# A change to a kernel

A Trainium2 kernel in Tile. Each change is traced through the code before it is run; then its result is given, and at the end why.

## The inputs

From the reference program:

~~~python
D_MODEL = 1024
BATCH = 1
SEQ = 512
DEPTH = 2
DEC_BATCH = 8
DEC_SEQ = 8
PAST_LEN = 4096
PAGE_SIZE = 128
N_POOL_LAYERS = (DEPTH + 1) // 2
N_GDN_LAYERS = DEPTH // 2
POOL_WINDOWS = (2, 4, 8, 16)
N_POOL_GROUPS = len(POOL_WINDOWS)
POOL_GROUP_DIM = D_MODEL // N_POOL_GROUPS
POOL_BUF = max(POOL_WINDOWS) - 1
GDN_K_HEADS = 8
GDN_V_HEADS = 16
GDN_HEAD_K = 128
GDN_HEAD_V = 128
GDN_QK_DIM = GDN_K_HEADS * GDN_HEAD_K
GDN_V_DIM = GDN_V_HEADS * GDN_HEAD_V
GDN_CONV_DIM = 2 * GDN_QK_DIM + GDN_V_DIM
GDN_IN_DIM = GDN_CONV_DIM + GDN_V_DIM + 2 * GDN_V_HEADS
CONV_WIDTH = 4
CHUNK = 64
D_FF = -(-8 * D_MODEL // (3 * 256)) * 256
EPS = 1e-6
kernel_name = 'hybrid_pool_gdn_decoder_step'
_drawn_inputs = setup_inputs
def setup_inputs(seed: int = 0) -> dict:
    key = jax.random.key(seed)
    ks = jax.random.split(key, 20)
    f32 = jnp.float32
    nrm = lambda k, s: jax.random.normal(k, s, f32)
    dt = jnp.exp(jax.random.uniform(ks[13], (N_GDN_LAYERS, GDN_V_HEADS), f32,
                                    jnp.log(0.001), jnp.log(0.1)))
    return {
        'x_prompt': nrm(ks[0], (BATCH, SEQ, D_MODEL)),
        'x_sample': nrm(ks[1], (DEC_BATCH, DEC_SEQ, D_MODEL)),
        'state_pool': nrm(ks[2], (N_POOL_LAYERS, DEC_BATCH, POOL_BUF, D_MODEL)),
        'state_gdn_conv': nrm(ks[3], (N_GDN_LAYERS, DEC_BATCH, CONV_WIDTH - 1, GDN_CONV_DIM)),
        'state_gdn_rec': 0.1 * nrm(ks[4], (N_GDN_LAYERS, DEC_BATCH, GDN_V_HEADS, GDN_HEAD_K, GDN_HEAD_V)),
        'norm_mix_pre': 1.0 + 0.05 * nrm(ks[5], (DEPTH, D_MODEL)),
        'norm_mix_post': 1.0 + 0.05 * nrm(ks[6], (DEPTH, D_MODEL)),
        'norm_ffn_pre': 1.0 + 0.05 * nrm(ks[7], (DEPTH, D_MODEL)),
        'norm_ffn_post': 1.0 + 0.05 * nrm(ks[8], (DEPTH, D_MODEL)),
        'pool_w': nrm(ks[9], (N_POOL_LAYERS, N_POOL_GROUPS, POOL_GROUP_DIM, POOL_GROUP_DIM)) * POOL_GROUP_DIM ** -0.5,
        'pool_scale': 1.0 + 0.1 * nrm(ks[10], (N_POOL_LAYERS, D_MODEL)),
        'gdn_w_in': nrm(ks[11], (N_GDN_LAYERS, D_MODEL, GDN_IN_DIM)) * D_MODEL ** -0.5,
        'gdn_conv_w': nrm(ks[12], (N_GDN_LAYERS, CONV_WIDTH, GDN_CONV_DIM)) * CONV_WIDTH ** -0.5,
        'gdn_a_log': jnp.log(jax.random.uniform(ks[14], (N_GDN_LAYERS, GDN_V_HEADS), f32, 1.0, 16.0)),
        'gdn_dt_bias': dt + jnp.log(-jnp.expm1(-dt)),
        'gdn_o_norm': 1.0 + 0.05 * nrm(ks[15], (N_GDN_LAYERS, GDN_HEAD_V)),
        'gdn_w_out': nrm(ks[16], (N_GDN_LAYERS, GDN_V_DIM, D_MODEL)) * GDN_V_DIM ** -0.5,
        'ffn_w_in': nrm(ks[17], (DEPTH, D_MODEL, 2 * D_FF)) * D_MODEL ** -0.5,
        'ffn_w_out': nrm(ks[18], (DEPTH, D_FF, D_MODEL)) * D_FF ** -0.5,
    }
def setup_inputs(seed=0):
    import zlib
    import numpy as np
    out = dict(_drawn_inputs(seed))
    spreads = {}
    factors = {}
    for name, (base, spread) in spreads.items():
        noise = np.random.default_rng([zlib.crc32(name.encode()), seed]).standard_normal(out[name].shape)
        drawn = base * np.exp(spread * noise) if base else spread * noise
        out[name] = __import__('jax').numpy.asarray(drawn.astype(out[name].dtype))
    for name, factor in factors.items():
        out[name] = (out[name] * factor).astype(out[name].dtype)
    return out
~~~

## The kernel

This version passes the check below. Parts that the changes do not touch are left out, as marked.

~~~python
import collections
import heapq
import random
from contextlib import ExitStack
import concourse.bass as bass
import concourse.tile as tile
from concourse import mybir
from concourse.masks import make_identity
from concourse._compat import with_exitstack
F32 = mybir.dt.float32
F32R = mybir.dt.float32r
I32 = mybir.dt.int32
# ... lines 13 to 17 left out
P = 128
D = 1024
NC = D // P
# ... lines 21 to 23 left out
SMP = NB * NT
T = SEQ + SMP
Half = collections.namedtuple("Half", "i o n")
HALVES = (Half(0, 0, 256), Half(1, 256, 320))
EVEN = (Half(0, 0, 288), Half(1, 288, 288))
EV = 288
KQ = NC // 2
# ... lines 31 to 37 left out
KH = 8
VH = 16
# ... lines 40 to 42 left out
SPANS = SEQ // P
SP1 = SPANS + 1
# ... lines 45 to 51 left out
class Plan:
    LAT = {"PE": 55.0, "ACT": 36.0, "DVE": 36.0, "POOL": 70.0, "SP": 60.0}
    ENGINES = ("PE", "ACT", "DVE", "POOL", "SP")
# ... lines 55 to 66 left out
        self.gone, self.ends, self.home, self.after = set(), set(), {}, {}
# ... lines 68 to 94 left out
    def region(ap):
# ... lines 96 to 98 left out
        if ap.space == DRAM:
            lo = ap.offset
            hi = lo + sum(s * (c - 1) for s, c in dims) + 1
            return lo, hi, 1
# ... lines 103 to 123 left out
    @staticmethod
    def rows(ap):
        n = list(ap.ap)[0][1]
        return 32 if n <= 32 else 64 if n <= 64 else 128
    def cost(self, eng, method, out, ins, k):
        n = self.size(out)
# ... lines 130 to 136 stand in the diff
            if ins[0].dtype != F32:
                t = 0.4375 * n + 6.5
            elif method == "transpose":
                t = max(n / 1.2 + 2, 62.0)
            else:
                t = 2 * (n / 1.2 + 4.5)
# ... lines 143 to 147 left out
        if eng == "ACT":
            extra = 93 * sum(self.is_ap(k.get(w)) for w in ("scale", "bias")) + (100 if "accum_out" in k else 0)
            t = 0.833 * max(n, 16) + (170 if ps else 205) + extra
            return t - 102, t
        if eng == "POOL":
            if method in ("memset", "tensor_copy"):
                t = 0.85 * n + (100 if method == "memset" else 183)
            elif method == "affine_select":
# ... lines 156 to 172 left out
    def put(self, method, calls, a, k):
# ... lines 174 to 180 left out
        for x in ins + outs:
            if x.space == PSUM:
                self.holds.setdefault(x.tensor.name, set()).add(i)
# ... lines 184 to 231 left out
    def finish(self):
# ... lines 233 to 240 left out
        for i in range(n - 1, -1, -1):
            e = ops[i][7]
            hold, done = ops[i][1][e]
# ... lines 244 to 275 left out
    def backward(self, order, times):
        ops, succ = self.ops, self.succ
        n = len(ops)
        eng, start, span, hold, then = [None] * n, [0.0] * n, [0.0] * n, [0.0] * n, {}
        for (i, e), (t, end) in zip(reversed(order), reversed(times)):
# ... lines 281 to 297 left out
        for _ in range(n):
# ... lines 299 to 304 left out
            for j in ops[i][4]:
                if eng[j] == e == "PE":
                    by = hold[j]
                else:
                    by = self.LAT[e] + (ops[j][1]["SP"][1] if eng[j] == "SP" else span[j])
# ... lines 310 to 314 left out
    def forward(self, rank):
# ... lines 316 to 322 left out
        mode, dma = {}, 0.0
# ... lines 324 to 375 left out
        while todo:
# ... lines 377 to 399 left out
            if e == "POOL":
# ... lines 401 to 410 left out
            elif e == "DVE" and port["POOL"] > t + 300:
# ... lines 412 to 416 left out
            hold, done = ops[i][1][e]
            m = ops[i][5]
            if m and m != mode.get(e):
                if e in mode:
                    change = self.TURN[e][abs(m - mode[e]) > 500]
                    hold, done = hold + change, done + change
                mode[e] = m
            if e == "PE":
                note(t, ops[i][6])
                done += hold * (fast - 1)
                hold *= fast
            taken[i] = True
            todo -= 1
            if e == "DVE" and ops[i][8] or e == "POOL" and ops[i][9] != "memset":
                other = port["POOL" if e == "DVE" else "DVE"]
                late = max(other - 130.0 - t, 0.0)
                hold, done = hold + late, done + late
                if e == "DVE" or ops[i][9] == "tensor_tensor":
                    port[e] = t + done
# ... lines 436 to 443 stand in the diff
                still[name] -= 1
                quiet[name] = max(quiet.get(name, 0.0), end)
            for j in succ[i]:
                at = t + hold if ops[j][7] == e == "PE" else end + self.LAT[ops[j][7]]
                when[j] = max(when[j], at)
# ... lines 449 to 473 left out
):
    nc = tc.nc
    plan = Plan(tc)
    PE, ACT, DVE, POOL, SP = (plan.engine(**{name: real}) for name, real in (
        ("PE", nc.tensor), ("ACT", nc.scalar), ("DVE", nc.vector), ("POOL", nc.gpsimd), ("SP", nc.sync)))
    EITHER = plan.engine(DVE=nc.vector, POOL=nc.gpsimd)
    mult, add, sub = ALU.mult, ALU.add, ALU.subtract
    def pool(name, bufs=1, space=None, stack=ctx):
        kw = {} if space is None else {"space": space}
        return stack.enter_context(tc.tile_pool(name=name, bufs=bufs, **kw))
    cst = pool("cst")
    hp = pool("hp")
    dp = pool("dp", space=DRAM)
    epsd = cst.tile([P, 2], F32, name="epsd")
    POOL.memset(epsd[:, 0:1], EPS)
    POOL.memset(epsd[:, 1:2], P * EPS)
    eps_c = epsd[:, 0:1]
    epsq_c = epsd[:, 1:2]
    warm = cst.tile([P, 1], F32, name="warm")
    ACT.activation(warm, eps_c, AF.Sqrt)
    ident = cst.tile([P, P], F32, name="ident")
    make_identity(nc, ident)
    ones = cst.tile([P, P], F32, name="ones")
    POOL.memset(ones, 1.0)
    t_le = cst.tile([P, P], F32, name="t_le")
    POOL.affine_select(t_le, ones, [[1, P]], ALU.is_ge, 0.0, base=0, channel_multiplier=-1)
    rcnt = cst.tile([P, 16], F32, name="rcnt")
    for t in range(16):
        POOL.memset(rcnt[:, t:t + 1], 1.0 / (t + 1))
    plan.start()
    plan.idle = ones
    seqm2 = cst.tile([P, NB], F32, name="seqm2")
    for h in range(2):
        sm = seqm2[h * SMP:(h + 1) * SMP]
        POOL.affine_select(sm, ones[:SMP, :NB], [[-NT, NB]], ALU.is_ge, 0.0, base=0, channel_multiplier=1)
        POOL.affine_select(sm, sm, [[NT, NB]], ALU.is_ge, 0.0, base=NT - 1, channel_multiplier=-1)
    seqm = seqm2[:SMP]
    prm = cst.tile([P, 73], F32, name="prm")
    cwt = cst.tile([P, P], F32, name="cwt")
# ... lines 513 to 519 left out
    og_d = dp.tile([VH, P, T], F32, name="og_d")
    z_d = dp.tile([VH, P, T], F32, name="z_d")
    gc_d = dp.tile([VH, SEQ], F32, name="gc_d")
    y_d = [dp.tile([NC, P, h.n], F32, name="y_d%d" % h.o) for h in HALVES]
    sp = pool("gsmp")
    bet = sp.tile([P, SP1, VH], F32, name="bet")
    gH = sp.tile([SMP, VH], F32R, name="gH")
    gL = sp.tile([SMP, VH], F32R, name="gL")
    ngs = sp.tile([P, SPANS, VH], F32, name="ngs")
    gce = sp.tile([P, SP1, VH], F32, name="gce")
# ... lines 530 to 535 stand in the diff
    nk = sp.tile([P, SP1, KH], F32, name="nk")
    psp = pool("psum", space=PSUM)
    RING = {"A": (0, 1, 2), "B": (3, 4, 5), "n0": (6,), "n1": (7,),
            "s": (0, 1, 2), "m": (3, 4), "k": (6, 5), "x": (7,), "e": (0, 1, 2, 5), "g": (6,)}
    turns = dict.fromkeys(RING, 0)
    def bank(tag, shape=(P, 512)):
        i = RING[tag][turns[tag] % len(RING[tag])]
        turns[tag] += 1
        idle = psp.tile([P, 512], F32, name="ps_w", tag="b%d" % i, bufs=1)
        t = psp.tile(list(shape), F32, name="ps_" + tag, tag="b%d" % i, bufs=1)
        plan.bank(i, idle, t)
        return t
# ... lines 548 to 555 stand in the diff
        DVE.tensor_tensor(s_le.rearrange("p (b t) -> p b t", b=NB),
                          t_le[:SMP, :SMP].rearrange("p (b t) -> p b t", b=NB),
                          seqm.unsqueeze(2).to_broadcast([SMP, NB, NT]), op=mult)
        DVE.tensor_tensor(s_gt.rearrange("p (b t) -> p b t", b=NB),
                          t_gt[:SMP, :SMP].rearrange("p (b t) -> p b t", b=NB),
                          seqm.unsqueeze(2).to_broadcast([SMP, NB, NT]), op=mult)
        DVE.tensor_copy(s_le2[:, SMP:], s_le)
        DVE.tensor_copy(s_gt2[:, SMP:], s_gt)
        s_gt_r = cst.tile([SMP, P], F32R, name="s_gt_r")
        DVE.tensor_copy(s_gt_r, s_gt2)
        s_in = cst.tile([P, SMP], F32, name="s_in")
        for h in range(2):
            q = slice(h * SMP, (h + 1) * SMP)
            DVE.tensor_tensor(s_in[q].rearrange("p (b t) -> p b t", b=NB), t_le[q, q].rearrange("p (b t) -> p b t", b=NB),
                              seqm2[q].unsqueeze(2).to_broadcast([SMP, NB, NT]), op=mult)
        s_st = cst.tile([P, SMP], F32, name="s_st")
        for h in range(2):
            q = slice(h * SMP, (h + 1) * SMP)
            DVE.tensor_tensor(s_st[q], s_in[q], ident[q, q], op=sub)
        eye2 = cst.tile([P, 32, 16], F32, name="eye2")
        par = cst.tile([P, 1], F32, name="par")
        for q in range(4):
            POOL.affine_select(par[32 * q:32 * q + 32], ones[:32, 0:1], [[0, 1]], ALU.is_ge, 0.0,
                               base=-16, channel_multiplier=1)
        eyo = tmp.tile([P, 32, 16], F32, name="eyo", tag="nacc1", bufs=1)
        POOL.memset(eye2, 0.0)
        POOL.memset(eyo, 0.0)
        POOL.affine_select(eye2, eye2, [[1, 32], [-2, 16]], ALU.not_equal, 1.0, base=0, channel_multiplier=0)
# ... lines 584 to 590 stand in the diff
        def __init__(self, stack, raw, bufs):
            self.p = pool("wp", stack=stack)
            self.raw, self.bufs = raw, bufs
        def load(self, src, row, col, nk, n=P, eng=EITHER):
            raw = self.p.tile([P, 8, P], F32, name="wraw", tag="wraw", bufs=self.raw)[:, :nk, :n]
            SP.dma_start(raw, src[row:row + nk * P, col:col + n].rearrange("(k p) m -> p k m", p=P))
            return self.split(raw, eng)
        def split(self, raw, eng=EITHER):
            _, nk, n = raw.shape
            h = self.p.tile([P, 8, P], F32R, name="wh", tag="wh", bufs=self.bufs)[:, :nk, :n]
            l = self.p.tile([P, 8, P], F32R, name="wl", tag="wl", bufs=self.bufs)[:, :nk, :n]
            ACT.activation(h, raw, AF.Copy)
            eng.tensor_tensor(l, raw, h.bitcast(F32), op=sub)
            return h, l
    def mm3(ps, w, acts, nk, first=True, last=True):
        wh, wl = w
        for k in range(nk):
# ... lines 608 to 610 left out
            PE.matmul(ps, wl[:, k], ah, start=False, stop=last and k == nk - 1)
    def h_of(hf):
        return lambda k: h_at(k, hf.o, hf.n)
    def split2(src, hi, lo):
        ACT.activation(hi, src, AF.Copy)
        EITHER.tensor_tensor(lo, src, hi.bitcast(F32), op=sub)
    def halftile(tp, what, hf, bufs, shape=None):
        return tp.tile(list(shape or (P, hf.n)), F32, name=what, tag="%s%d" % (what, hf.i), bufs=bufs)
    def add_sq(tp, acc, src, c, hf):
        if c == 0:
            acc.append(halftile(tp, "nacc", hf, 1))
            ACT.activation(acc[0], src, AF.Square)
        else:
            sq = halftile(tp, "nsq", hf, 2)
# ... lines 625 to 627 left out
            else:
                EITHER.tensor_tensor(acc[0], acc[0], sq, op=add)
    def rsqrt(y, v, t):
        DVE.tensor_scalar(y.bitcast(I32), v.bitcast(I32), -0.5, MAGIC, op0=mult, op1=add)
        for _ in range(3):
            DVE.scalar_tensor_tensor(out=t, in0=y, scalar=-0.5, in1=v, op0=mult, op1=mult)
            DVE.tensor_tensor(t, t, y, op=mult)
            DVE.scalar_tensor_tensor(out=y, in0=t, scalar=1.5, in1=y, op0=add, op1=mult)
    def rstd(tp, acc, hf, on_dve=False):
# ... lines 637 to 642 left out
        rc = halftile(tp, "nrc", hf, 1, (P, 4))[:, :len(offs)]
        if on_dve:
            v, t = (halftile(tp, w, hf, 1, (P, 4))[:, :len(offs)] for w in ("nv", "nt"))
            DVE.tensor_scalar(v, ps[:, :len(offs)], 1.0 / D, EPS, op0=mult, op1=add)
            rsqrt(rc, v, t)
        else:
            ACT.activation(rc, ps[:, :len(offs)], AF.Sqrt, bias=eps_c, scale=1.0 / D)
            DVE.reciprocal(rc, rc)
        dg = halftile(tp, "ndg", hf, 1)
        DVE.tensor_tensor(dg[:, :256].rearrange("p (i t) -> p i t", i=2), ident.unsqueeze(1).to_broadcast([P, 2, P]),
                          rc[:, :2].unsqueeze(2).to_broadcast([P, 2, P]), op=mult)
# ... lines 654 to 658 left out
    def post_norm(tp, x, m, acc, hf, gpost, acc2, on_dve=False):
        r = rstd(tp, acc, hf, on_dve)
        for c in range(NC):
# ... lines 662 to 665 left out
            EITHER.tensor_tensor(xc, xc, mc, op=add)
            if acc2 is not None:
                add_sq(tp, acc2, xc, c, hf)
    def pre_norm(tp, x, acc, hf, gpre, on_dve=False, keep=None):
        r = rstd(tp, acc, hf, on_dve)
# ... lines 671 to 680 left out
    class Strassen:
# ... lines 682 to 700 left out
        def load(self, src, cols):
# ... lines 702 to 706 left out
            lo, up = slice(0, KQ), slice(KQ, NC)
# ... lines 708 to 749 left out
    def ffn(layer, x, y, wts, xp, ap_, tp, head, finish, beside=None, turn=None):
# ... lines 751 to 818 left out
    with ExitStack() as s0:
# ... lines 820 to 822 left out
        tp = pool("tp0", stack=s0)
        with ExitStack() as st:
# ... lines 825 to 859 left out
            for g in (3, 2, 1, 0):
# ... lines 861 to 868 left out
                POOL.affine_select(t_, t_, [[POOL_BUF, NB], [0, NT]], ALU.is_ge, 0.0, base=POOL_BUF - 1,
                                   channel_multiplier=-1)
                POOL.affine_select(t_, t_, [[-POOL_BUF, NB], [-1, NT]], ALU.is_gt, 0.0, base=win - POOL_BUF,
                                   channel_multiplier=1)
# ... lines 873 to 888 left out
            def residual(tt, hi):
                n = P if tt < SPANS else SMP
                for c4 in range(0, NC, 4):
# ... lines 892 to 894 left out
                    ACT.activation(x[:, c4:c4 + 4, tt * P:tt * P + n], px[:, :, :n], AF.Copy)
# ... lines 896 to 902 left out
            for hf in HALVES:
# ... lines 904 to 906 left out
                for tt in mine:
                    tokens(tt)
                    residual(tt, hi)
                    if hi == 0 and tt == 0:
                        ps = bank("n0")
                        PE.transpose(ps[:, :73], prow, ident[:73, :73])
                        ACT.activation(prm, ps[:, :73], AF.Copy)
                if hi == 0:
# ... lines 915 to 921 left out
                    ACT.activation(cwt, ps[:, :P], AF.Copy)
                    load_x(3)
                    grow = ip.tile([P, D], F32, name="grow")
                    SP.dma_start(grow, norm_mix_pre[0:1, :].to_broadcast([P, D]))
# ... lines 926 to 930 left out
                for gi, g in enumerate((3, 2, 1, 0)):
                    dH = ip.tile([P, 2, n], F32R, name="dH", tag="dH", bufs=2)
                    dL = ip.tile([P, 2, n], F32R, name="dL", tag="dL", bufs=2)
                    for j in range(2):
# ... lines 935 to 943 left out
                        ACT.activation(dH[:, j, :256], ps[:, :256], AF.Copy, scale=gn)
                        DVE.scalar_tensor_tensor(out=dL[:, j, :256], in0=ps[:, :256], scalar=gn,
                                                 in1=dH[:, j, :256].bitcast(F32), op0=mult, op1=sub)
                        if hi == 1:
                            PE.matmul(ps[:, 256:n], xns[SPANS][:, cs], bs[g], start=True, stop=False)
                            PE.matmul(ps[:, 256:n], stp[:, cs], bt[g], start=False, stop=True)
                            ACT.activation(dH[:, j, 256:], ps[:, 256:n], AF.Copy)
                            DVE.tensor_tensor(dL[:, j, 256:], ps[:, 256:n], dH[:, j, 256:].bitcast(F32), op=sub)
                    wh, wl = pw[g // 2 * 2]
                    for m in range(2):
# ... lines 954 to 958 left out
                        ACT.activation(yc, ps, AF.Copy, scale=prm[:, G_PS + c:G_PS + c + 1])
                        add_sq(tp, acc, yc, 2 * gi + m, hf)
                post_pre(tp, x, y, acc, hf, G_MPOST, G_FPRE)
                SP.dma_start(x_m[:, :, o0:o0 + n], x[:, :, o0:o0 + n])
            POOL.tensor_tensor(grow[96:], xns[SPANS - 1][96:], grow[96:], op=mult)
            SP.dma_start(np_prompt[0, 0], grow[P - POOL_BUF:])
        plan.close("ip")
        with ExitStack() as st:
            ap_ = pool("ffn_act", stack=st)
            back = []
            def finish0(hf, acc):
                if not back:
                    back.append(xp.tile([P, NC, T], F32, name="xb", tag="x", bufs=1))
                    for h in EVEN:
                        SP.dma_start(back[0][:, :, h.o:h.o + h.n], x_m[:, :, h.o:h.o + h.n])
                at = slice(hf.o, hf.o + hf.n)
                acc2 = []
# ... lines 976 to 982 stand in the diff
    w_in = gdn_w_in[0]
    def inv32(ap_, W):
        A = ap_.tile([P, 32, 32], F32, name="ia", tag="ia", bufs=1)
        XT = ap_.tile([P, 2, 512], F32, name="ii", tag="ii", bufs=1)
        X = XT[:, 0].rearrange("p (j i) -> p j i", j=32)
        for b in range(4):
            s = slice(32 * b, 32 * b + 32)
            DVE.transpose(A[s], W[s, :, 32 * b:32 * b + 32].rearrange("p h i -> p i h").unsqueeze(2)
                          .to_broadcast([32, 32, 2, 16]))
            yield 1.2
        EITHER.tensor_copy(X, eye2)
        for m in range(31, 0, -1):
            lo = m // 2
            tv = XT[:, 1, :m * (16 - lo)].rearrange("p (j i) -> p j i", j=m)
            DVE.tensor_tensor(tv, A[:, m, :m].unsqueeze(2).to_broadcast([P, m, 16 - lo]),
                              X[:, m:m + 1, lo:].to_broadcast([P, m, 16 - lo]), op=mult)
            DVE.tensor_tensor(X[:, :m, lo:], X[:, :m, lo:], tv, op=sub)
            yield 2 * (m * (16 - lo) + 60) / 700
# ... lines 1001 to 1005 left out
    with ExitStack() as st:
# ... lines 1007 to 1009 left out
        def gates():
# ... lines 1011 to 1019 left out
            row = piece(2, VH)
            SP.dma_start(row[:, 0], gdn_a_log.to_broadcast([P, VH]))
            SP.dma_start(row[:, 1], gdn_dt_bias.to_broadcast([P, VH]))
            wab = wts.load(w_in, 0, CONV + VDIM, NC, 2 * VH)
            abt = cp_.tile([2 * VH, T], F32, name="abt", tag="ia", bufs=1)
            for hf in HALVES:
                _, o0, n = hf
                ps = bank("g")[:2 * VH, :n]
                mm3(ps, wab, h_of(hf), NC)
                ACT.activation(abt[:, o0:o0 + n], ps, AF.Copy)
            ps = bank("g")[:, :SP1 * 2 * VH].rearrange("p (t m) -> p t m", t=SP1)
            for tt in range(SPANS):
                PE.transpose(ps[:, tt], abt[:, tt * P:(tt + 1) * P], ident[:2 * VH, :2 * VH])
            PE.transpose(ps[:SMP, SPANS], abt[:, SEQ:], ident[:2 * VH, :2 * VH])
            PE.matmul(ps[SMP:, SPANS], abt[:, SEQ:], ident[:2 * VH, :2 * VH], start=True, stop=True)
            ab = piece(SP1, 2 * VH)
            ACT.activation(ab, ps, AF.Copy)
            ACT.activation(bet, ab[:, :, :VH], AF.Sigmoid)
            ea = piece(VH)
            ACT.activation(ea, row[:, 0], AF.Exp)
            xx = piece(SP1, VH)
            DVE.tensor_tensor(xx, ab[:, :, VH:], row[:, 1].unsqueeze(1).to_broadcast([P, SP1, VH]), op=add)
            e1 = piece(SP1, VH)
# ... lines 1043 to 1045 left out
            DVE.scalar_tensor_tensor(out=e1, in0=xx, scalar=0.0, in1=e1, op0=ALU.max, op1=add)
            g = piece(SP1, VH)
            DVE.scalar_tensor_tensor(out=g, in0=e1, scalar=-1.0, in1=ea.unsqueeze(1).to_broadcast([P, SP1, VH]),
                                     op0=mult, op1=mult)
            DVE.tensor_copy(gH, g[:SMP, SPANS])
            DVE.tensor_tensor(gL, g[:SMP, SPANS], gH.bitcast(F32), op=sub)
            ps = bank("g")[:VH, :SEQ]
            for s in range(SPANS):
                PE.matmul(ps[:, s * P:(s + 1) * P], g[:, s], t_le, start=True, stop=True)
            gcr = cp_.tile([VH, SEQ], F32, name="gcr", tag="T01", bufs=1)
            ACT.activation(gcr, ps, AF.Copy)
            SP.dma_start(gc_d, gcr)
            gx = cp_.tile([SMP, NB, VH], F32, name="gx", tag="rs", bufs=2)
            DVE.tensor_tensor(gx, g[:SMP, SPANS:SP1].to_broadcast([SMP, NB, VH]),
                              seqm.unsqueeze(2).to_broadcast([SMP, NB, VH]), op=mult)
            for dst, mp, ms in ((gce, t_le, s_le2), (kde, t_gt, s_gt2)):
                ps = bank("g")[:, :SP1 * VH].rearrange("p (t m) -> p t m", t=SP1)
                PE.matmul(ps[:, :SPANS], mp, g[:, :SPANS], start=True, stop=True)
                PE.matmul(ps[:, SPANS], ms, g[:SMP, SPANS], start=True, stop=True)
                if dst is gce:
                    ACT.activation(ngs, ps[:, :SPANS], AF.Copy, scale=-1.0)
                ACT.activation(dst, ps, AF.Exp)
            ps = bank("g")[:, :(SPANS + NB) * VH].rearrange("p (t m) -> p t m", m=VH)
# ... lines 1069 to 1080 left out
        def project(G, out, zh=()):
# ... lines 1082 to 1086 left out
            vs = gp.tile([P, 4, P], F32, name="vs", tag="vs", bufs=2)
            kt = gp.tile([P, SPANS, 2, P], F32, name="kt", tag="kt", bufs=2)
            out.append((qk, vt, qks, vs, kt))
# ... lines 1090 to 1105 left out
            ACT.activation(cst_t.rearrange("p c b r -> p c (b r)"), cp, AF.Copy)
# ... lines 1107 to 1115 left out
            def finish(j, kind, i, u, dst, dss):
                if kind == "k":
                    pv = bank("x", (P, SPANS, P))
                    for s in range(SPANS):
                        PE.transpose(pv[:, s], dst[:, s * P:(s + 1) * P], ident)
                    ACT.activation(kt[:, :, i], pv, AF.Copy)
# ... lines 1122 to 1124 left out
                elif kind == "q":
                    pv = bank("x", (P, SPANS, P))
                    for s in range(SPANS):
                        PE.transpose(pv[:, s], dst[:, s * P:(s + 1) * P], ident)
                    for s in range(SPANS):
                        ACT.activation(u[:, s * P:(s + 1) * P], pv[:, s], AF.Square, accum_out=ksq[:, s, 2 + i:3 + i])
                    if j == 3:
# ... lines 1132 to 1134 left out
                        hh = slice(2 * G, 2 * G + 2)
                        rn = pp.tile([P, SP1, 4], F32, name="rn", tag="rn", bufs=1)
                        vt_ = pp.tile([P, 2, SP1, 4], F32, name="rv", tag="rv", bufs=1)
                        DVE.tensor_scalar(vt_[:, 0, :SPANS], ksq, EPS, None, op0=add)
                        DVE.tensor_scalar(vt_[:, 0, SPANS], pst, EPS, None, op0=add)
                        rsqrt(rn, vt_[:, 0], vt_[:, 1])
                        DVE.tensor_tensor(nk[:, :, hh], rn[:, :, 0:2], vt_[:, 0, :, 0:2], op=mult)
                        DVE.tensor_scalar(rq[:, :, hh], rn[:, :, 2:4], float(P) ** -0.5, None, op0=mult)
                        DVE.tensor_tensor(rn[:, :, 0:2], rn[:, :, 0:2], rn[:, :, 0:2], op=mult)
                        for c in range(2):
# ... lines 1145 to 1150 stand in the diff
                    kh = 2 * G + i // 2
                    pv = bank("x", (P, SPANS, P))
                    for s in range(SPANS):
                        PE.transpose(pv[:, s], dst[:, s * P:(s + 1) * P], ident)
# ... lines 1155 to 1161 stand in the diff
                psA, psB = both
                if len(pend) == 2:
                    finish(*pend.pop(0))
                u = pp.tile([P, SP1 * P], F32, name="u", tag="u", bufs=UB)
                us = u[:, UW:UTOT].rearrange("p (b s) -> p b s", b=NB)
                POOL.memset(u[:, :CW - 1], 0.0)
                EITHER.tensor_copy(us[:, :, :CW - 1], cst_t[:, j])
                ACT.activation(u[:, CW - 1:CW - 1 + 256], psA, AF.Copy)
                ACT.activation(u[:, CW - 1 + 256:UW], psB[:, :256], AF.Copy)
                ACT.activation(us[:, :, CW - 1:], psB[:, 256:].rearrange("p (b t) -> p b t", b=NB), AF.Copy)
                EITHER.tensor_copy(nct[:, j, :CW - 1], u[:, SEQ:UW])
                EITHER.tensor_copy(nct[:, j, CW - 1:].rearrange("p (b r) -> p b r", b=NB), us[:, :, NT:])
                nn = UTOT - (CW - 1)
                ac = pp.tile([P, UTOT], F32, name="ac", tag="ac", bufs=ACB)
                ACT.activation(ac[:, :nn], u[:, :nn], AF.Copy, scale=cwt[:, cc:cc + 1])
                for w in range(1, CW):
                    DVE.scalar_tensor_tensor(out=ac[:, :nn], in0=u[:, w:w + nn],
                                             scalar=cwt[:, w * 32 + cc:w * 32 + cc + 1], in1=ac[:, :nn],
                                             op0=mult, op1=add)
# ... lines 1181 to 1188 left out
                if kind != "v":
                    EITHER.tensor_tensor(sqs[:, j].rearrange("p (x t) -> p x t", x=2), dup(dss), dup(dss), op=mult)
# ... lines 1191 to 1196 left out
            for j4 in range(2):
# ... lines 1198 to 1201 left out
                ACT.activation(nco, pn_, AF.Copy)
# ... lines 1203 to 1225 left out
        POOL.memset(BD, 0.0)
        kx = cp_.tile([P, NB * (P + NT)], F32, name="kx")
        POOL.memset(kx, 0.0)
        E2 = [slice(0, SMP), slice(SMP, P)]
        def sample_front(G, qks, Ts, Qs, ks):
            de = cp_.tile([P, 2, 2, SMP], F32, name="des", tag="sn", bufs=1)
# ... lines 1232 to 1234 left out
            for i, src in enumerate((gH, gL)):
                gt = gts[:, i]
                EITHER.tensor_tensor(gt, s_le.unsqueeze(1).to_broadcast([SMP, 4, SMP]),
                                   src[:, h4].bitcast(F32).unsqueeze(2).to_broadcast([SMP, 4, SMP]), op=mult)
                PE.matmul(ps, s_gt_r, gt, start=i == 0, stop=i == 1)
            for e, q in enumerate(E2):
                ACT.activation(de[q, 0], ps[q].rearrange("p (d e) i -> p d e i", e=2)[:, :, e], AF.Exp)
            DVE.tensor_tensor(de[:, 1], de[:, 0], s_st.unsqueeze(1).to_broadcast([P, 2, SMP]), op=mult)
            DVE.tensor_tensor(de[:, 0], de[:, 0], s_in.unsqueeze(1).to_broadcast([P, 2, SMP]), op=mult)
            yield 0.6
            for hd in range(2):
                pk = bank("k")
                pkv = pk[:, :P].rearrange("p (x i) -> p x i", x=2)
                pt = pk[:, P:2 * P]
# ... lines 1249 to 1251 left out
                for e, q in enumerate(E2):
                    h = 4 * G + 2 * hd + e
                    DVE.scalar_tensor_tensor(out=BD[q, hd, q], in0=pkv[q, 0], scalar=bet[q, SPANS, h:h + 1],
                                             in1=de[q, 1, hd], op0=mult, op1=mult)
                    DVE.tensor_tensor(Qs[:, hd, e], pkv[q, 1], de[q, 0, hd], op=mult)
                ACT.activation(ks[:, hd], pt, AF.Copy)
                DVE.tensor_tensor(ks[E2[1], hd], pt[E2[1]], ks[E2[1], hd].bitcast(F32), op=sub)
                yield 0.8
            sn = cp_.tile([P, 4, 2, P], F32, name="sn", tag="sn", bufs=1)
            BT, M2T, R, V = (sn[:, i] for i in range(4))
# ... lines 1262 to 1267 left out
            ACT.activation(BT, pb[:, :2], AF.Copy)
# ... lines 1269 to 1272 left out
            ACT.activation(M2T, pb[:, 2:], AF.Copy)
            DVE.tensor_tensor(R, pb[:, :2], ident.unsqueeze(1).to_broadcast([P, 2, P]), op=add)
# ... lines 1275 to 1277 left out
            ACT.activation(V, pb[:, :2], AF.Copy)
# ... lines 1279 to 1281 left out
            DVE.tensor_tensor(R, R, pb[:, :2], op=add)
# ... lines 1283 to 1285 left out
            for e, q in enumerate(E2):
                for c in E2:
                    DVE.tensor_tensor(Ts[:, :, e, c], R[q, :, q], pb[q, :2, q], op=sub)
            yield 0.5
        def sample_heads(G, qks, vs, Ts, Qs, ks, oss):
            lo, up = E2
            for hd in range(2):
                kh = 2 * G + hd
                h2 = slice(2 * kh, 2 * kh + 2)
                S0 = []
                for b4, tag in ((0, "ia"), (4, "ii")):
                    s_ = cp_.tile([P, 4, 2, P], F32, name="St", tag=tag, bufs=1)
                    for e in range(2):
                        SP.dma_start(s_[:, :, e], state_gdn_rec[0, b4:b4 + 4, 2 * kh + e].rearrange("b k v -> k b v"))
                    S0.append(s_)
                for x_ in range(2):
                    EITHER.tensor_copy(kx.rearrange("p (b w) -> p b w", b=NB)[:, :, x_ * SMP:x_ * SMP + NT],
                                    qks[:, hd, x_].rearrange("p (b t) -> p b t", b=NB))
                km = cp_.tile([P, NB, P], F32R, name="km", tag="T01", bufs=1)
                EITHER.tensor_tensor(km, ks[:, hd:hd + 1].bitcast(F32).to_broadcast([P, NB, P]),
                                   seqm2.unsqueeze(2).to_broadcast([P, NB, P]), op=mult)
                pk = bank("k", (P, 2, 2 * P))
                for i in range(4):
                    for j in range(4):
                        b, q = 4 * (j % 2) + i, slice(32 * j, 32 * j + 32)
                        PE.matmul(pk[q, 0], kx[:, b * P + 32 * j:b * P + 32 * j + 32], S0[b // 4][:, b % 4],
                                  start=i == 0, stop=i == 3, tile_position=(0, 32 * j))
                for i in range(2):
# ... lines 1314 to 1336 stand in the diff
                    PE.matmul(po[up, 0, e * P:(e + 1) * P], Qs[:, hd, e], vn[up, e], start=True, stop=True,
                              tile_position=(SMP, SMP))
                o = vs[up, 2 * hd:2 * hd + 2]
                DVE.scalar_tensor_tensor(out=o, in0=po[up, 0].rearrange("p (e v) -> p e v", e=2),
                                         scalar=rq[up, SPANS, kh:kh + 1], in1=t1, op0=mult, op1=add)
                for e in range(2):
                    jk = cp_.tile([P, P], F32, name="jk", tag="Rs", bufs=1)[up]
                    ACT.activation(jk, o[:, e], AF.Square, accum_out=oss[up, SPANS, 2 * hd + e:2 * hd + e + 1])
                yield 0.6
                for b in range(0, NB, 2):
                    pS = bank("s", (P, 2, 2, P))
                    for bb in range(2):
                        PE.matmul(pS[:, bb], km[:, b + bb], vH, start=True, stop=False)
                        PE.matmul(pS[:, bb], km[:, b + bb], vL, start=False, stop=True)
                    sv = S0[b // 4][:, b % 4:b % 4 + 2]
                    DVE.tensor_tensor(sv, sv, pS, op=add)
                    if b % 4 == 2:
                        for e in range(2):
                            SP.dma_start(nr_sample[0, b - 2:b + 2, 2 * kh + e].rearrange("b k v -> k b v"),
                                              S0[b // 4][:, :, e])
                    yield 0.5
        def scan(G, qk, vt, QD, kt, Uv, oss):
            S = [None, None]
            for s in range(SPANS):
                sl = slice(s * P, (s + 1) * P)
                st8 = {}
                for hd in range(2):
                    vv = vt[:, s, 2 * hd:2 * hd + 2]
                    hh = slice(4 * G + 2 * hd, 4 * G + 2 * hd + 2)
                    rs = vv
                    t1 = None
                    if s > 0:
                        pk = bank("k", (P, 2, 2 * P))
                        PE.matmul(pk[:, 0], qk[:, hd, 0, sl], S[hd], start=True, stop=True)
                        PE.matmul(pk[:, 1], qk[:, hd, 1, sl], S[hd], start=True, stop=True)
                        rs = cp_.tile([P, 2, P], F32, name="rs", tag="rs", bufs=2)
                        for e in range(2):
                            h = 4 * G + 2 * hd + e
# ... lines 1375 to 1382 stand in the diff
                    vv, rs, t1, hh = st8[hd]
                    pv = bank("s", (P, 2, 2 * P))
                    for e in range(2):
                        PE.matmul(pv[:, 0, e * P:(e + 1) * P], Uv[:, 2 * hd + e, s], rs[:, e], start=True, stop=True)
                    vn = cp_.tile([P, 2, P], F32, name="vn", tag="vn", bufs=2)
# ... lines 1388 to 1394 stand in the diff
                    vv, vn, ve, t1, hh = st8[hd]
                    ps = bank("s")[:, :2 * P]
                    PE.matmul(ps, kt[:, s, hd], ve, start=True, stop=True)
                    Sn = cp_.tile([P, 2, P], F32, name="S%d" % hd, tag="S%d" % hd, bufs=2)
                    for e in range(2):
                        h = 4 * G + 2 * hd + e
                        if s == 0:
                            ACT.activation(Sn[:, e], ps[:, e * P:(e + 1) * P], AF.Copy)
                        else:
                            DVE.scalar_tensor_tensor(out=Sn[:, e], in0=S[hd][:, e], scalar=glp[:, s, h:h + 1],
                                                     in1=ps[:, e * P:(e + 1) * P], op0=mult, op1=add)
                    S[hd] = Sn
                    yield 1.0
                for hd in range(2):
                    vv, vn, ve, t1, hh = st8[hd]
                    po = bank("s", (P, 2, 2 * P))
                    for e in range(2):
                        PE.matmul(po[:, 0, e * P:(e + 1) * P], QD[:, 2 * hd + e, s], vn[:, e], start=True, stop=True)
# ... lines 1413 to 1419 stand in the diff
                        jk = cp_.tile([P, P], F32, name="jk", tag="Rs", bufs=1)
                        ACT.activation(jk, vv[:, e], AF.Square, accum_out=oss[:, s, 2 * hd + e:2 * hd + e + 1])
                    yield 0.6
            for hd in range(2):
                SP.dma_start(nr_prompt[0, 0, 4 * G + 2 * hd:4 * G + 2 * hd + 2].rearrange("h k v -> k h v"), S[hd])
        def core(G, pr_, out):
            qk, vt, qks, vs, kt = pr_
            QD = cp_.tile([P, 4, SPANS, P], F32, name="QD", tag="QD", bufs=1)
            oss = cp_.tile([P, SP1, 4], F32, name="oss", tag="oss", bufs=2)
            POOL.memset(oss[:, SPANS], 1.0)
            out.append(oss)
            TQ = cp_.tile([P, 2, 2, P], F32, name="TQ", tag="TQ", bufs=1)
            Ts, Qs = TQ[:SMP], TQ[SMP:, :, :, :SMP]
            ks = cp_.tile([P, 2, P], F32R, name="ks", tag="ks", bufs=1)
            Uv = Uw.rearrange("p (h s) i -> p h s i", h=4)
            h4 = slice(4 * G, 4 * G + 4)
# ... lines 1436 to 1442 stand in the diff
                sl = slice(s * P, (s + 1) * P)
                de = QD[:, :, s]
                for hd in range(2):
                    pk = bank("k")
                    pkv = pk[:, :2 * P].rearrange("p (x i) -> p x i", x=2)
                    PE.matmul(pkv, qk[:, hd, 0, sl], qk[:, hd, :, sl], start=True, stop=True)
                    for e in range(2):
                        h = 2 * hd + e
                        DVE.scalar_tensor_tensor(out=Uv[:, h, s], in0=pkv[:, 0],
                                                 scalar=bet[:, s, 4 * G + h:4 * G + h + 1], in1=de[:, h],
                                                 op0=mult, op1=mult)
                    DVE.tensor_tensor(QD[:, 2 * hd:2 * hd + 2, s], pkv[:, 1:2].to_broadcast([P, 2, P]),
                                      de[:, 2 * hd:2 * hd + 2], op=mult)
# ... lines 1456 to 1462 left out
            for t in (T01, Rs, R2[:64]):
                POOL.memset(t, 0.0)
# ... lines 1465 to 1471 left out
            def out_of(pr, to, j, c, scale=1.0):
                for i in range(2):
                    q = 64 * i + 32 * j
                    ACT.activation(to(slice(8 * i, 8 * i + 8)), pr[q:q + 32, :, c], AF.Copy, scale=scale)
            lo, up = slice(0, 32), slice(32, 64)
            for b, c in ((0, lo), (2, up)):
# ... lines 1478 to 1480 left out
            for u in range(16):
                for i, c in enumerate((lo, up)):
                    PE.matmul(pr[E[i], u], Uw[:, u, E[i]], T01[:, u, c], start=True, stop=True, tile_position=(0, 64 * i))
            ACT.activation(Rs[Q[1], :, lo], pr[Q[1]], AF.Copy)
            ACT.activation(Rs[Q[3], :, up], pr[Q[3]], AF.Copy)
            DVE.transpose(T01[Q[1], :, up], Uw[Q[1], :, Q[1]])
            POOL.memset(T01[Q[2], :, up], 0.0)
            pu, pt = bank("s", (P, 8, 64)), bank("s", (P, 8, 64))
            products(pt, lambda un: Uw[:, un, :64], lambda un: Rs[:, un, lo], 32)
            products(pu, lambda un: Rs[:, un], odd)
            out_of(pt, lambda us: T01[Q[1], us, lo], 1, lo, -1.0)
            out_of(pu, lambda us: Uw[Q[0], us, Q[1]], 0, lo, -1.0)
            out_of(pu, lambda us: Uw[Q[2], us, Q[3]], 1, up, -1.0)
            pr = bank("k", (P, 8, 64))
            products(pr, lambda un: Uw[:, un, 64:], lambda un: T01[:, un])
            for i in range(2):
                ACT.activation(R2[64:, 8 * i:8 * i + 8], pr[E[i]], AF.Copy)
            pu = bank("s", (P, 8, 64))
            products(pu, lambda un: R2[:, un], lambda un: Uw[:, un, 64:])
            for i in range(2):
                ACT.activation(Uw[:64, 8 * i:8 * i + 8, 64:], pu[E[i]], AF.Copy, scale=-1.0)
            yield from braid(scan(G, qk, vt, QD, kt, Uv, oss), sample_heads(G, qks, vs, Ts, Qs, ks, oss), 2)
        def gate_norm(pr_, oss):
            up = E2[1]
            ACT.activation(oss, oss, AF.Sqrt, bias=eps_c, scale=1.0 / P)
            DVE.reciprocal(oss, oss)
            o = pr_[3][up]
            DVE.tensor_tensor(o, o, oss[up, SPANS].unsqueeze(2).to_broadcast([SMP, 4, P]), op=mult)
        def gate(G, h, pr_, oss, zz=None):
            vt = pr_[1]
            EITHER.tensor_tensor(vt[:, :, h], vt[:, :, h],
                                             oss[:, :SPANS, h:h + 1].to_broadcast([P, SPANS, P]), op=mult)
# ... lines 1513 to 1522 left out
        def gate_s(pr_, zss):
            up = E2[1]
# ... lines 1525 to 1541 left out
        def load_o(c, h, his=(0, 1)):
            og = pp.tile([P, SP1 * P], F32, name="og", tag="u", bufs=UB)[:, :T]
            lo, up = HALVES[his[0]].o, sum(HALVES[his[-1]][1:])
# ... lines 1545 to 1616 left out
    tp = pool("tp1", stack=s2)
# ... lines 1618 to 1716 left out
~~~

## The check

Each version is built for the chip and then run in the instruction-level simulator with its race detector on. The run must end, and the outputs must be finite and agree with the reference within bounds. A version can fail by a data race, a semaphore race, a deadlock, NaN or inf, wrong values, a read of memory that it has not written, or a refusal by the build. The simulator fills memory that was never written with NaN and refuses most reads of bytes that still belong to an earlier tile. Tile gives a tile its slot at its first write; tiles of one tag take their slots in the order in which the code first writes them, while other ready work may be reordered; a deadlock over slots is found when the kernel is built.

## Change 1, to the kernel above

~~~diff
--- before.py
+++ after.py
@@ -130,7 +130,7 @@
         if method == "dma_start":
             m = n * list(out.ap)[0][1]
             hold = 2500.0 if out.space == DRAM and ins[0].space == DRAM else 400.0 if m > 16384 else 350.0
-            return hold, 2000.0 + m * 4 / 240.0
+            return hold, 2700.0 + m * 4 / 240.0
         ps = any(x.space == PSUM for x in ins)
         if eng == "PE":
             rows = self.rows(ins[0])
@@ -436,8 +436,8 @@
             free[e] = t + hold
             end = t + done
             if e == "SP":
-                dma = max(dma, t + 1400) + (done - 2000)
-                end = dma + 600
+                dma = max(dma, t + 1400) + (done - 2700)
+                end = dma + 1300
             order.append((i, e))
             times.append((t, end))
             for name in ops[i][10]:
@@ -530,6 +530,7 @@
     gcq = sp.tile([P, SP1, VH], F32, name="gcq")
     ngc = sp.tile([P, SP1, VH], F32, name="ngc")
     kde = sp.tile([P, SP1, VH], F32, name="kde")
+    bk = sp.tile([P, SP1, VH], F32, name="bk")
     gls = sp.tile([P, NB, VH], F32, name="gls")
     glp = sp.tile([P, SPANS, VH], F32, name="glp")
     rq = sp.tile([P, SP1, KH], F32, name="rq")
@@ -548,8 +549,6 @@
     def masks(tmp):
         t_gt = cst.tile([P, P], F32, name="t_gt")
         POOL.affine_select(t_gt, ones, [[-1, P]], ALU.is_gt, 0.0, base=0, channel_multiplier=1)
-        bar = cst.tile([P, P], F32, name="bar")
-        DVE.tensor_scalar(bar, t_gt, -1e30, None, op0=mult)
         s_le2 = cst.tile([SMP, P], F32, name="s_le2")
         s_gt2 = cst.tile([SMP, P], F32, name="s_gt2")
         s_le, s_gt = s_le2[:, :SMP], s_gt2[:, :SMP]
@@ -584,7 +583,7 @@
         POOL.affine_select(eyo, eyo, [[1, 32], [-2, 16]], ALU.not_equal, 1.0, base=-1, channel_multiplier=0)
         DVE.tensor_tensor(eyo, eyo, eye2, op=sub)
         DVE.scalar_tensor_tensor(out=eye2, in0=eyo, scalar=par, in1=eye2, op0=mult, op1=add)
-        return t_gt, bar, s_le2, s_gt2, s_gt_r, s_in, s_st, eye2
+        return t_gt, s_le2, s_gt2, s_gt_r, s_in, s_st, eye2
     def dup(ap):
         return ap.unsqueeze(1).to_broadcast([ap.shape[0], 2, ap.shape[1]])
     class Weights:
@@ -976,7 +975,7 @@
                 post_norm(tp, back[0], y, acc, hf, G_FPOST, acc2)
                 SP.dma_start(x_d[:, :, at], back[0][:, :, at])
                 pre_norm(tp, back[0], acc2, hf, G_MPRE + NC)
-            t_gt, bar, s_le2, s_gt2, s_gt_r, s_in, s_st, eye2 = masks(tp)
+            t_gt, s_le2, s_gt2, s_gt_r, s_in, s_st, eye2 = masks(tp)
             s_le = s_le2[:, :SMP]
             ffn(0, x, y, wts, xp, ap_, tp, 6, finish0)
     plan.close("xp0", "tp0", "ffn_act")
@@ -1145,6 +1144,7 @@
                             h2 = slice(4 * G + 2 * c, 4 * G + 2 * c + 2)
                             DVE.tensor_tensor(bet[:, :, h2], bet[:, :, h2], rn[:, :, c:c + 1].to_broadcast([P, SP1, 2]),
                                               op=mult)
+                            DVE.tensor_tensor(bk[:, :, h2], bet[:, :, h2], kde[:, :, h2], op=mult)
                             DVE.tensor_tensor(gcq[:, :, h2], gce[:, :, h2],
                                               rq[:, :, 2 * G + c:2 * G + c + 1].to_broadcast([P, SP1, 2]), op=mult)
                 else:
@@ -1155,7 +1155,7 @@
                     DVE.tensor_tensor(vt[:, :, i], pv, nk[:, :SPANS, kh:kh + 1].to_broadcast([P, SPANS, P]), op=mult)
                     pv = bank("x")[:SMP, :P]
                     PE.transpose(pv, dss, ident)
-                    DVE.tensor_scalar(vs[:SMP, i], pv, nk[:SMP, SPANS, kh:kh + 1], None, op0=mult)
+                    ACT.activation(vs[:SMP, i], pv, AF.Copy, scale=nk[:SMP, SPANS, kh:kh + 1])
             for j, (kind, i, cc) in enumerate(chunks):
                 both = early[j:j + 1]
                 yield from halves(wts.load(w_in, 0, cc * P, NC), both)
@@ -1314,23 +1314,28 @@
                     EITHER.tensor_tensor(S0[i], S0[i], gls[:, 4 * i:4 * i + 4, h2].unsqueeze(3).to_broadcast([P, 4, 2, P]),
                                        op=mult)
                 sn = cp_.tile([P, 4, 2, P], F32, name="sn", tag="sn", bufs=1)
-                rs, t1, vn, ve = sn[lo, 0], sn[up, 1], sn[:, 2], sn[:, 3]
+                rs, t1, vn = sn[lo, 0], sn[up, 1], sn[:, 2]
                 for e in range(2):
                     h = 2 * kh + e
                     DVE.scalar_tensor_tensor(out=rs[:, e], in0=pk[lo, 0, e * P:(e + 1) * P],
                                              scalar=ngc[lo, SPANS, h:h + 1], in1=vs[lo, 2 * hd + e], op0=mult, op1=add)
-                DVE.tensor_tensor(t1, pk[up, 0].rearrange("p (e v) -> p e v", e=2),
-                                  gcq[up, SPANS, h2].unsqueeze(2).to_broadcast([SMP, 2, P]), op=mult)
+                for e in range(2):
+                    ACT.activation(t1[:, e], pk[up, 0, e * P:(e + 1) * P], AF.Copy,
+                                   scale=gcq[up, SPANS, 2 * kh + e:2 * kh + e + 1])
                 yield 3.5
                 pv = bank("s", (P, 2, 2 * P))
                 for e in range(2):
                     PE.matmul(pv[:, 0, e * P:(e + 1) * P], Ts[:, hd, e], rs[:, e], start=True, stop=True)
                 DVE.tensor_tensor(vn, pv[:, 0].rearrange("p (e v) -> p e v", e=2),
                                   bet[:, SPANS, h2].unsqueeze(2).to_broadcast([P, 2, P]), op=mult)
-                EITHER.tensor_tensor(ve, vn, kde[:, SPANS, h2].unsqueeze(2).to_broadcast([P, 2, P]), op=mult)
                 vH = cp_.tile([P, 2, P], F32R, name="vH", tag="vH", bufs=1)
                 vL = cp_.tile([P, 2, P], F32R, name="vL", tag="vL", bufs=1)
-                split2(ve, vH, vL)
+                for e in range(2):
+                    by = bk[:, SPANS, 2 * kh + e:2 * kh + e + 1]
+                    ve = pv[:, 0, e * P:(e + 1) * P]
+                    ACT.activation(vH[:, e], ve, AF.Copy, scale=by)
+                    DVE.scalar_tensor_tensor(out=vL[:, e], in0=ve, scalar=by, in1=vH[:, e].bitcast(F32),
+                                             op0=mult, op1=sub)
                 yield 0.6
                 po = bank("s", (P, 2, 2 * P))
                 for e in range(2):
@@ -1375,8 +1380,9 @@
                             DVE.scalar_tensor_tensor(out=rs[:, e], in0=pk[:, 0, e * P:(e + 1) * P],
                                                      scalar=ngc[:, s, h:h + 1], in1=vv[:, e], op0=mult, op1=add)
                         t1 = cp_.tile([P, 2, P], F32, name="t1", tag="t1", bufs=2)
-                        DVE.tensor_tensor(t1, pk[:, 1].rearrange("p (e v) -> p e v", e=2),
-                                          gcq[:, s, hh].unsqueeze(2).to_broadcast([P, 2, P]), op=mult)
+                        for e in range(2):
+                            ACT.activation(t1[:, e], pk[:, 1, e * P:(e + 1) * P], AF.Copy,
+                                           scale=gcq[:, s, hh.start + e:hh.start + e + 1])
                         yield 1.2
                     st8[hd] = (vv, rs, t1, hh)
                 for hd in range(2):
@@ -1388,7 +1394,9 @@
                     DVE.tensor_tensor(vn, pv[:, 0].rearrange("p (e v) -> p e v", e=2),
                                       bet[:, s, hh].unsqueeze(2).to_broadcast([P, 2, P]), op=mult)
                     ve = cp_.tile([P, 2, P], F32, name="ve", tag="ve", bufs=2)
-                    EITHER.tensor_tensor(ve, vn, kde[:, s, hh].unsqueeze(2).to_broadcast([P, 2, P]), op=mult)
+                    for e in range(2):
+                        ACT.activation(ve[:, e], pv[:, 0, e * P:(e + 1) * P], AF.Copy,
+                                       scale=bk[:, s, hh.start + e:hh.start + e + 1])
                     yield 1.2
                     st8[hd] = (vv, vn, ve, t1, hh)
                 for hd in range(2):
@@ -1413,7 +1421,7 @@
                     pov = po[:, 0].rearrange("p (e v) -> p e v", e=2)
                     rqc = rq[:, s, 2 * G + hd:2 * G + hd + 1]
                     if t1 is None:
-                        DVE.tensor_scalar(vv, pov, rqc, None, op0=mult)
+                        ACT.activation(vv, pov, AF.Copy, scale=rqc)
                     else:
                         DVE.scalar_tensor_tensor(out=vv, in0=pov, scalar=rqc, in1=t1, op0=mult, op1=add)
                     for e in range(2):
@@ -1436,7 +1444,7 @@
             for s in range(SPANS):
                 de = QD[:, :, s]
                 SP.dma_start(de, gc_d[h4, s * P:(s + 1) * P].unsqueeze(0).to_broadcast([P, 4, P]))
-                EITHER.tensor_tensor(de, de, bar.unsqueeze(1).to_broadcast([P, 4, P]), op=add)
+                POOL.affine_select(de, de, [[0, 4], [1, P]], ALU.is_ge, -1e30, base=0, channel_multiplier=-1)
                 for h in range(4):
                     ACT.activation(de[:, h], de[:, h], AF.Exp, bias=ngs[:, s, 4 * G + h:4 * G + h + 1])
             for s in range(SPANS):
~~~

### Trace

1. The diff, in its order.
 - `cost`: the DMA `done` constant goes from 2000 to 2700. Numbers only.
 - `forward`: subtracts 2700, and sets `end = dma + 1300`. Numbers only.
 - `sp` pool: new tile `bk` [P, SP1, VH], F32.
 - `masks`: the tile `bar` in `cst` and its DVE write go. The return and its unpacking lose one name.
 - `project`, kind "q", j == 3: new DVE product `bk = bet * kde`, columns `h2`.
 - `project`, kind "v": `vs[:SMP, i]` moves from DVE to ACT, reading a bank of ring "x" (7).
 - `sample_heads`: `t1` moves to ACT in two halves. `ve` becomes a PSUM view of `pv`, and `vH`/`vL` come straight from it with scale `bk`. `sn[:, 3]` is unused.
 - `scan`: `t1` (bank of ring "k") and `ve` (ring "s") move to ACT in two halves. At s = 0 `vv` moves to ACT.
 - `core`: the add of `bar` becomes a POOL `affine_select` in place on `QD[:, :, s]`.

2. Cost constants. Do the two places still agree? `cost` returns `2700.0 + m * 4 / 240.0`, and `forward` uses `(done - 2700)`, which leaves m*4/240 as before. The old end was `dma + 600` on base 2000, and the new one is `dma + 1300` on base 2700: both grow by 700. The backward pass reads `ops[j][1]["SP"][1]`, the same cost. These figures feed only the planner: its ranking of work and its simulated times. They can alter the order in which instructions are emitted, but not a value or a recorded dependence. The code that builds `succ` is left out, so how slots enter the plan cannot be traced here. The visible order in which tiles are taken is followed in step 8.

3. Space and names. `bk` takes 5*16*4 = 320 bytes per partition, and `bar` gave back 128*4 = 512. The need falls. Is `bar` still read? The printed reads were its own write, the return, the unpacking and the add in `core`, and all four are changed. Both the return and the unpacking list eight names in the same order: `t_gt, s_le2, s_gt2, s_gt_r, s_in, s_st, eye2` is in fact seven, on both sides. They match.

4. The causal mask. The old sum added -1e30 where `t_gt` is 1, that is where p - i > 0. The new call has pattern `[[0, 4], [1, P]]`, `is_ge`, multiplier -1, so the test is i - p >= 0 and failing elements take -1e30. The same form builds `t_le` with `[[1, P]]`, multiplier -1, which is used as the p <= i mask. At p = 5: i = 4 gives -1, filled; i = 5 gives 0, kept; i = 127 kept. At p = 0 all are kept, and at p = 127 only i = 127. The 4 heads have step 0, so each gets the same mask. The region is [P, 4, P] in both operands, and two pattern dims match two free dims. The fill replaces rather than adds, yet Exp of -1e30 plus `ngs` is 0 either way. The operand is in SBUF, which POOL may access. The DMA writes `de` first and ACT Exp reads it afterwards; Tile derives both waits from the tile's accesses. The mask is equal.

5. Who writes `bk` before it is read? Its inputs are `bet` and `kde`. The line stands just after `bet` is multiplied in place by the squared `rn`, so `bk` uses the final `bet`, as `vn` does. `kde` is written in the loop `for dst, mp, ms in ((gce, ...), (kde, ...))`, with no yield between the two trips. The neighbouring line already reads `gce` for `gcq`, so is there a point with `gce` written and `kde` not? Only inside that loop, whose body is printed whole and never gives way. Both fill all SP1 rows, and column SPANS on 128 partitions through `s_le2` and `s_gt2` [SMP, P] as the stationary operands.
 Columns: G = 0, c = 0 gives 0:2, c = 1 gives 2:4; G = 3, c = 1 gives 14:16. All 16 are filled. The reads for G use 4G + 2hd + e, or 2*kh + e with kh = 2G + hd: the same number. `gcq` and `bet` of the same G are filled in this very loop, so `bk` is ready wherever they are.

6. The algebra in `scan`. Old: ve = (pv*bet)*kde. New: ve = pv*(bet*kde). These differ by rounding only. `hh` is `slice(4 * G + 2 * hd, ...)`, so `hh.start + e` is an integer column: for G = 1, hd = 1, e = 1 it is 7. It is set before the `if s > 0` block, and is unpacked from `st8[hd]` in the second loop. `t1`: the old product took `gcq[:, s, hh]` per e, the new one column e of that slice, both from `pk[:, 1]`. Both halves of `t1` and of `ve` are written, so the later whole reads, `PE.matmul(ps, kt[:, s, hd], ve, ...)` and `in1=t1`, find every byte.
 At s = 0 `vv` is also `rs`. ACT overwrites it after PE read `rs[:, e]` for `pv`, and `po` itself depends on `vn`, which depends on `pv`. Tile also records the write-after-read. DVE did the same write before, and only the engine differs. The Square reads `vv` next on ACT: a read after write on one engine. Strict queue order is not completion, but Tile generates the wait.

7. `sample_heads`. Here `t1 = sn[up, 1]` lies on partitions 64 to 127; its input `pk[up, 0, ...]` and scale `gcq[up, SPANS, ...]` start at 64 too. The scale is [64, 1].
 `vH` is ACT's scaled copy into F32R, and `vL` is (ve*by) - vH on DVE. The pair `dH`/`dL` in the passing code uses this form, with PSUM input and a [P, 1] scale. If ACT and DVE round the product differently by a bit, `vL` absorbs it, since it is taken against the stored `vH`. Each DVE instruction has one tensor input from PSUM (`in0`), and `in1` is SBUF, so the Trainium skill's PSUM page limit of one is kept.
 `vH` and `vL` are filled for e = 0 and 1 before the matmuls with `km`. Is the name `ve` read later? The printed code after it uses `vn`, `vH` and `vL`. `pv` has 128 written partitions: `Ts[:, hd, e]` is SMP x P stationary, filled for both `c` of `E2`. `vn` read the same range before.

8. Banks. `pv` in ring "s" now has more readers: ACT and DVE on one bank. The Trainium skill's PSUM page says that any two engines on the same bank and quadrant at once collide, reads included. Do `vn` on DVE and `vH` or `ve` on ACT run together? Tile serializes any same-bank pair of two engines within a tensor, and `pv` is one tile, so they are ordered. The same holds for `pk`, with DVE `rs` and ACT `t1`.
 Can the longer hold make a slot cycle? In `sample_heads` `pv` is taken, written and read with no yield before its last reader `vL`. The next `bank("s")`, `po`, is taken after that. In `scan`, `pv` is likewise finished before `yield 1.2`, and `pk` before its yield. So in the braid no reader of a bank is traced after a later tile of the same bank. Tags "ve" (2 bufs) and "vH"/"vL" (1 buf) take turns as before: vH of hd = 1 waits for the `pS` matmuls of hd = 0, which are traced earlier. `ve` no longer waits for `vn`, which removes an edge and adds none toward a later tile.

9. `vs[:SMP, i]`: the scale `nk[:SMP, SPANS, kh:kh + 1]` is [64, 1] F32, starting at partition 0 like `pv` and the output. AF.Copy with a pointer scale appears with `cwt`. `vs` up rows are written later, by `sample_heads`. `nk` for kh is filled in the j == 3 branch, which the old line also needed; who fills it has not moved.

10. Weighing. No step leaves a fault open. The riskiest new access is the pair of ACT and DVE reads of `pv` with scale `bk`. Its scale is closed by `bk[:, :, h2] = bet * kde` beside the `gcq` line, and its bank by Tile's same-bank ordering. The mask direction is closed by the `t_le` form. What remains is the changed emission order from the planner, whose slot handling is left out. The forecast is that the run ends and agrees with the reference.

Verdict before the run: it passes the check (chance of passing: 90 in 100).

### Result

The version passed the check.

## Why change 1 passed

A near version produced NaN or inf:

~~~text
NonfiniteError: dt.float32@QD_1761_set+1536:[[2048, 128], [1, 128]]_acted has 271 nonfinite elements, 1.654052734375%
~~~

From that version to this one:

~~~diff
--- before.py
+++ after.py
@@ -1445,7 +1445,7 @@
                 de = QD[:, :, s]
                 SP.dma_start(de, gc_d[h4, s * P:(s + 1) * P].unsqueeze(0).to_broadcast([P, 4, P]))
+                POOL.affine_select(de, de, [[0, 4], [1, P]], ALU.is_ge, -1e30, base=0, channel_multiplier=-1)
                 for h in range(4):
                     ACT.activation(de[:, h], de[:, h], AF.Exp, bias=ngs[:, s, 4 * G + h:4 * G + h + 1])
-                POOL.affine_select(de, de, [[0, 4], [1, P]], ALU.is_ge, 0.0, base=0, channel_multiplier=-1)
             for s in range(SPANS):
                 sl = slice(s * P, (s + 1) * P)
~~~

The place most easily broken is the decay mask. `de` holds the cumulative gate of column i, and Exp adds `ngs`, the negated value of row p. Since `g` is a product with `scalar=-1.0`, the cumulative sum falls. For i < p the exponent is therefore positive and grows with p - i, and fp32 Exp overflows past about 88.

The line that keeps it right is `POOL.affine_select(de, de, [[0, 4], [1, P]], ALU.is_ge, -1e30, ...)`, placed before `ACT.activation(de[:, h], de[:, h], AF.Exp, ...)`. Elements with i < p take -1e30 and Exp gives 0. Kept elements have exponents at or below 0, up to rounding.

The near version ran Exp on the raw difference and selected with fill 0.0 afterwards. Its message names `QD_1761_set` with pattern `[[2048, 128], [1, 128]]` and the suffix `_acted`. That is one head's 128 x 128 block of one span; 271 of 16384 is the printed 1.654%. The suffix likely means the Exp output. The later select would have overwritten those elements, but the checker stops at inf on the way. The rule comes from the message and the code's arithmetic. `bk` is sound too: it is formed from the final `bet` and from `kde`, beside the `gcq` line.

On a chip. No chip run of this version is shown, and a pass in the simulator leaves that open.

The trace in hindsight. The forecast was right. Step 4 decided it: orientation, fill and "Exp of -1e30 plus `ngs` is 0". It never asked what Exp gives for i < p if unmasked, so step 10 ranked the `pv` reads as riskiest.

Step 3: "Both the return and the unpacking list eight names" is false; both lists hold seven, as its next words say.

Step 8: "`ve` no longer waits for `vn`" goes too far by the same-bank rule that step cites: in the written order `vn` reads `pv` on DVE first, and unless the planner emits the ACT read ahead of it, the ACT read follows it. What is surely gone is the data edge.

Steps 2 and 10 leave the planner's slot handling to unseen lines; the pass settles that doubt for the build. Bank ordering in step 8 rests on the Tile notes.

To carry over. When a causal mask on a decay matrix is rewritten, work out the exponent's sign on the masked side; where it is positive and can pass about 88, check that the mask acts on the exponent before Exp, for example with a large negative fill: a zero fill after Exp still lets inf arise on the way.
